# A change to a kernel

A Trainium2 kernel in Tile. Each change is traced through the code before it is run; then its result is given, and at the end why.

## The inputs

From the reference program:

~~~python
D_MODEL = 2048
BATCH = 1
SEQ = 256
DEPTH = 1
FOX_HEADS = 8
FOX_HEAD_DIM = 128
FOX_WIDTH = FOX_HEADS * FOX_HEAD_DIM
NSA_HEADS = 8
NSA_KV_GROUPS = 2
NSA_HPG = NSA_HEADS // NSA_KV_GROUPS
NSA_QK_DIM = 192
NSA_V_DIM = 128
NSA_WIDTH = NSA_HEADS * NSA_V_DIM
CMP_BLOCK = 32
CMP_STRIDE = 16
CMP_HIDDEN = 256
SEL_BLOCK = 64
SEL_TOPK = 16
SEL_LOCAL = 2
FORCE_SCORE = 1.0e4
WINDOW = 512
Q_BLOCK = 128
SEL_Q_CHUNK = 32
KV_K = NSA_KV_GROUPS * NSA_QK_DIM
KV_V = NSA_KV_GROUPS * NSA_V_DIM
D_FF = -(-(8 * D_MODEL) // (3 * 256)) * 256
RMS_EPS = 1e-6
IN_SPLITS = (FOX_WIDTH, FOX_WIDTH, FOX_WIDTH, FOX_HEADS,
             NSA_HEADS * NSA_QK_DIM, KV_K, KV_V, KV_K, KV_V, KV_K, KV_V,
             3 * NSA_HEADS, D_MODEL, D_MODEL)
D_IN = sum(IN_SPLITS)
kernel_name = "hybrid_fox_nsa_gated_parallel_block"
_drawn_inputs = setup_inputs
def setup_inputs(seed: int = 0) -> dict:
    key = jax.random.key(seed)
    ks = jax.random.split(key, 24)
    f32 = jnp.float32
    L = DEPTH
    def nrm(k, shape, fan_in):
        return jax.random.normal(k, shape, f32) * fan_in ** -0.5
    def gain(k, shape):
        return 1.0 + 0.02 * jax.random.normal(k, shape, f32)
    return {
        "x": jax.random.normal(ks[0], (BATCH, SEQ, D_MODEL), f32),
        "norm_attn": gain(ks[1], (L, D_MODEL)),
        "w_in": nrm(ks[2], (L, D_MODEL, D_IN), D_MODEL),
        "fox_f_bias": 3.0 + 0.1 * jax.random.normal(ks[3], (L, FOX_HEADS), f32),
        "fox_q_gain": gain(ks[4], (L, FOX_HEAD_DIM)),
        "fox_k_gain": gain(ks[5], (L, FOX_HEAD_DIM)),
        "nsa_q_gain": gain(ks[6], (L, NSA_QK_DIM)),
        "nsa_kc_gain": gain(ks[7], (L, NSA_QK_DIM)),
        "nsa_ks_gain": gain(ks[8], (L, NSA_QK_DIM)),
        "nsa_kw_gain": gain(ks[9], (L, NSA_QK_DIM)),
        "cmp_pe_k": 0.02 * jax.random.normal(ks[10], (L, CMP_BLOCK, NSA_QK_DIM), f32),
        "cmp_w1_k": nrm(ks[11], (L, CMP_BLOCK * NSA_QK_DIM, CMP_HIDDEN), CMP_BLOCK * NSA_QK_DIM),
        "cmp_w2_k": nrm(ks[12], (L, CMP_HIDDEN, NSA_QK_DIM), CMP_HIDDEN),
        "cmp_pe_v": 0.02 * jax.random.normal(ks[13], (L, CMP_BLOCK, NSA_V_DIM), f32),
        "cmp_w1_v": nrm(ks[14], (L, CMP_BLOCK * NSA_V_DIM, CMP_HIDDEN), CMP_BLOCK * NSA_V_DIM),
        "cmp_w2_v": nrm(ks[15], (L, CMP_HIDDEN, NSA_V_DIM), CMP_HIDDEN),
        "w_up_fox": nrm(ks[16], (L, FOX_WIDTH, D_MODEL), FOX_WIDTH),
        "w_up_nsa": nrm(ks[17], (L, NSA_WIDTH, D_MODEL), NSA_WIDTH),
        "w_out": nrm(ks[18], (L, D_MODEL, D_MODEL), D_MODEL),
        "norm_ffn": gain(ks[19], (L, D_MODEL)),
        "w_ffn_gate": nrm(ks[20], (L, D_MODEL, D_FF), D_MODEL),
        "w_ffn_up": nrm(ks[21], (L, D_MODEL, D_FF), D_MODEL),
        "w_ffn_down": nrm(ks[22], (L, D_FF, D_MODEL), D_FF),
    }
def setup_inputs(seed=0):
    import zlib
    import numpy as np
    out = dict(_drawn_inputs(seed))
    spreads = {}
    factors = {'norm_attn': 6.419,
     'fox_f_bias': 4.567,
     'fox_q_gain': 8.0,
     'fox_k_gain': 8.0,
     'nsa_q_gain': 8.0,
     'nsa_kc_gain': 8.0,
     'nsa_ks_gain': 8.0,
     'nsa_kw_gain': 8.0,
     'cmp_pe_k': 8.0,
     'cmp_pe_v': 43.274,
     'norm_ffn': 4.047}
    for name, (base, spread) in spreads.items():
        noise = np.random.default_rng([zlib.crc32(name.encode()), seed]).standard_normal(out[name].shape)
        drawn = base * np.exp(spread * noise) if base else spread * noise
        out[name] = __import__('jax').numpy.asarray(drawn.astype(out[name].dtype))
    for name, factor in factors.items():
        out[name] = (out[name] * factor).astype(out[name].dtype)
    return out
~~~

## The kernel

This version passes the check below.

~~~python
from collections import deque
from contextlib import ExitStack
import concourse.bass as bass
import concourse.tile as tile
from concourse import mybir
from concourse.masks import make_identity
from concourse._compat import with_exitstack
F32 = mybir.dt.float32
F32R = mybir.dt.float32r
AF = mybir.ActivationFunctionType
ALU = mybir.AluOpType
AX = mybir.AxisListType
P = 128
D = 2048
KB = D // P
T = 256
NT = T // P
DFF = 5632
EPS = 1e-6
NEG = -1.0e30
FH, FD = 8, 128
NH, DK, DV = 8, 192, 128
NCB, STRIDE, CBLK, CHID = 15, 16, 32, 256
OFF_FQ, OFF_FK, OFF_FV, OFF_FL, OFF_NQ = 0, 1024, 2048, 3072, 3080
OFF_KC, OFF_VC, OFF_KS, OFF_VS, OFF_KW, OFF_VW = 4616, 5000, 5256, 5640, 5896, 6280
OFF_NG, OFF_GA, OFF_GB = 6536, 6560, 8608
RAW_BUFS, SPLIT_BUFS = 6, 5
LOAD_AHEAD, SPLIT_AHEAD = 8, 4
class Chunk:
    def __init__(self, src, nkb, n, mm, pre=None, done=None, need=None):
        self.src, self.nkb, self.n, self.mm = src, nkb, n, mm
        self.pre, self.done, self.need = pre, done, need
        self.raw = self.hi = self.lo = None
class Task:
    def __init__(self, gen):
        self.gen, self.wait, self.over = gen, 0, False
    def step(self):
        try:
            self.wait = next(self.gen) or 1
        except StopIteration:
            self.over = True
@with_exitstack
def hybrid_block(ctx: ExitStack, tc: tile.TileContext, x, norm_attn, w_in, fox_f_bias,
                 fox_q_gain, fox_k_gain, nsa_q_gain, nsa_kc_gain, nsa_ks_gain, nsa_kw_gain,
                 cmp_pe_k, cmp_w1_k, cmp_w2_k, cmp_pe_v, cmp_w1_v, cmp_w2_v,
                 w_up_fox, w_up_nsa, w_out, norm_ffn, w_ffn_gate, w_ffn_up, w_ffn_down, out):
    nc = tc.nc
    (x, norm_attn, w_in, fox_f_bias, fox_q_gain, fox_k_gain, nsa_q_gain, nsa_kc_gain,
     nsa_ks_gain, nsa_kw_gain, cmp_pe_k, cmp_w1_k, cmp_w2_k, cmp_pe_v, cmp_w1_v, cmp_w2_v,
     w_up_fox, w_up_nsa, w_out, norm_ffn, w_ffn_gate, w_ffn_up, w_ffn_down, out) = (
        a[0] for a in (
            x, norm_attn, w_in, fox_f_bias, fox_q_gain, fox_k_gain, nsa_q_gain, nsa_kc_gain,
            nsa_ks_gain, nsa_kw_gain, cmp_pe_k, cmp_w1_k, cmp_w2_k, cmp_pe_v, cmp_w1_v,
            cmp_w2_v, w_up_fox, w_up_nsa, w_out, norm_ffn, w_ffn_gate, w_ffn_up,
            w_ffn_down, out))
    const = ctx.enter_context(tc.tile_pool(name="const", bufs=1))
    wpool = ctx.enter_context(tc.tile_pool(name="wpool", bufs=1))
    big = ctx.enter_context(tc.tile_pool(name="big", bufs=12))
    work = ctx.enter_context(tc.tile_pool(name="work", bufs=1))
    dram = ctx.enter_context(tc.tile_pool(name="dram", bufs=1, space=bass.MemoryType.DRAM))
    psum = ctx.enter_context(tc.tile_pool(name="psum", bufs=1, space=bass.MemoryType.PSUM))
    ctx.enter_context(tc.manual_schedule())
    uid = [0]
    def nm(s):
        uid[0] += 1
        return f"{s}_{uid[0]}"
    def u8(shape, dt=F32):
        return big.tile(shape, dt, tag="u8", name=nm("u8"), bufs=12)
    def wk(shape, tag, bufs, dt=F32):
        return work.tile(shape, dt, tag=tag, name=nm(tag), bufs=bufs)
    def bank(tag):
        return psum.tile([P, 512], F32, tag=tag, name=nm(tag), bufs={"acc": 4, "S": 2, "tp": 1, "O": 1}[tag])
    xin = [u8([P, D]) for _ in range(NT)]
    for q in range(4):
        for t in range(NT):
            nc.sync.dma_start(xin[t][:, q * 512:(q + 1) * 512], x[t * P:(t + 1) * P, q * 512:(q + 1) * 512])
    vec = work.tile([46, P], F32, tag="pt", name="vec", bufs=2)
    nc.vector.memset(vec, 0.0)
    nc.scalar.dma_start(vec[0:16, :], norm_attn.rearrange("(k p) -> k p", p=P))
    nc.scalar.dma_start(vec[16:32, :], norm_ffn.rearrange("(k p) -> k p", p=P))
    row = lambda a: a.rearrange("(o p) -> o p", o=1)
    nc.scalar.dma_start(vec[32:33, :], row(fox_q_gain))
    nc.scalar.dma_start(vec[33:34, :], row(fox_k_gain))
    for j, g in enumerate((nsa_q_gain, nsa_kc_gain, nsa_ks_gain, nsa_kw_gain)):
        nc.scalar.dma_start(vec[34 + j:35 + j, :], row(g[0:P]))
        nc.scalar.dma_start(vec[38 + j:39 + j, 0:DK - P], row(g[P:DK]))
    pek = work.tile([16, 384], F32, tag="p3", name="pek", bufs=2)
    nc.scalar.dma_start(pek, cmp_pe_k.rearrange("(j i) d -> j (i d)", i=2))
    pev = work.tile([32, P], F32, tag="p3", name="pev", bufs=2)
    nc.scalar.dma_start(pev, cmp_pe_v)
    fbias = const.tile([P, FH], F32, name="fbias")
    nc.scalar.dma_start(fbias, fox_f_bias.partition_broadcast(P))
    ident = const.tile([P, P], F32, name="ident")
    make_identity(nc, ident)
    chunks = []
    tasks = []
    def spawn(gen):
        tk = Task(gen)
        tasks.append(tk)
        return tk
    def finish(tk):
        while not tk.over:
            tk.step()
        if tk in tasks:
            tasks.remove(tk)
    def slot():
        for tk in list(tasks):
            if tk.over:
                continue
            tk.wait -= 1
            if tk.wait <= 0:
                tk.step()
        tasks[:] = [tk for tk in tasks if not tk.over]
    def load(ch):
        ch.raw = wpool.tile([P, 1024], F32, tag="raw", name=nm("raw"), bufs=RAW_BUFS)
        nc.sync.dma_start(ch.raw[:, :ch.nkb * ch.n].rearrange("p (k n) -> p k n", k=ch.nkb),
                          ch.src.rearrange("(k p) n -> p k n", p=P))
    def split(ch):
        m = ch.nkb * ch.n
        hi = wpool.tile([P, 1024], F32R, tag="hi", name=nm("hi"), bufs=SPLIT_BUFS)
        lo = wpool.tile([P, 1024], F32R, tag="lo", name=nm("lo"), bufs=SPLIT_BUFS)
        nc.scalar.activation(hi[:, :m], ch.raw[:, :m], AF.Copy)
        nc.vector.tensor_tensor(lo[:, :m], ch.raw[:, :m], hi[:, :m].bitcast(F32), op=ALU.subtract)
        ch.hi = hi[:, :m].rearrange("p (k n) -> p k n", k=ch.nkb)
        ch.lo = lo[:, :m].rearrange("p (k n) -> p k n", k=ch.nkb)
    def gemm(src, c0, n, nkb, stat, done, need=None, order_last=False):
        accs = []
        res = []
        for kb0 in range(0, nkb, 2):
            first, last = kb0 == 0, kb0 + 2 >= nkb
            def pre(first=first):
                if first:
                    accs.extend(bank("acc") for _ in range(NT))
            def mm(ch, kb0=kb0, first=first, last=last):
                def one(t, j):
                    kb = kb0 + j
                    h, l = stat(kb, t, 0), stat(kb, t, 1)
                    o = accs[t][:, :n]
                    nc.tensor.matmul(o, h, ch.hi[:, j], start=first and j == 0, stop=False)
                    nc.tensor.matmul(o, h, ch.lo[:, j], start=False, stop=False)
                    nc.tensor.matmul(o, l, ch.hi[:, j], start=False, stop=last and j == 1)
                if last:
                    for t in range(NT):
                        for j in range(2):
                            one(t, j)
                else:
                    for j in range(2):
                        for t in range(NT):
                            one(t, j)
            fin = (lambda: done(accs)) if last else None
            nd = (lambda kb0=kb0: need(kb0)) if need else None
            res.append(Chunk(src[kb0 * P:(kb0 + 2) * P, c0:c0 + n], 2, n, mm, pre, fin, nd))
        return res
    vecT = const.tile([P, 46 + 48 + 32], F32, name="vecT")
    VA, VF, VQ, VK, VNA, VNB, VPK, VPV = 0, 16, 32, 33, 34, 38, 46, 94
    base = const.tile([P, 384], F32, name="base")
    maskF = const.tile([P, 384], F32, name="maskF")
    tri = const.tile([P, 256], F32, name="tri")
    slope = [2.0 ** -(h + 1) for h in range(NH)]
    nhalf = const.tile([P, 16], F32, name="nhalf")
    nc.gpsimd.memset(nhalf, -0.5)
    rx = const.tile([P, NT], F32, name="rx")
    rh = const.tile([P, NT], F32, name="rh")
    def constants():
        for o, t, n in ((0, 0, P), (P, 1, T)):
            nc.gpsimd.iota(base[:, o:o + n], pattern=[[1, n]], base=-t * P, channel_multiplier=-1,
                           allow_small_or_imprecise_dtypes=True)
            nc.gpsimd.memset(maskF[:, o:o + n], 0.0)
            for m in (base, maskF):
                nc.gpsimd.affine_select(out=m[:, o:o + n], in_=m[:, o:o + n], pattern=[[-1, n]],
                                        compare_op=ALU.is_ge, fill=NEG, base=t * P, channel_multiplier=1)
        nc.gpsimd.memset(tri, 1.0)
        nc.gpsimd.affine_select(out=tri[:, 0:P], in_=tri[:, 0:P], pattern=[[1, P]],
                                compare_op=ALU.is_ge, fill=0.0, base=0, channel_multiplier=-1)
    tp = bank("tp")
    nc.tensor.transpose(tp[:, 0:46], vec[0:46, :], ident[:46, :46])
    for y in range(3):
        nc.tensor.transpose(tp[:, VPK + 16 * y:VPK + 16 * y + 16], pek[:, y * P:(y + 1) * P], ident[:16, :16])
    nc.tensor.transpose(tp[:, VPV:VPV + 32], pev, ident[:32, :32])
    nc.vector.tensor_copy(vecT, tp[:, 0:46 + 48 + 32])
    def act_tiles(n):
        return [None] * n
    def stat_of(tiles):
        return lambda kb, t, part: tiles[kb // 4][:, part, kb % 4, t * P:(t + 1) * P]
    def transpose_gain(dst, srcs, q, gcol):
        for half in range(2):
            b = bank("tp")
            for j in range(2):
                for t in range(NT):
                    c = q * 512 + (half * 2 + j) * P
                    nc.tensor.transpose(b[:, (j * 2 + t) * P:(j * 2 + t + 1) * P], srcs[t][:, c:c + P], ident)
            for j in range(2):
                k = half * 2 + j
                g = vecT[:, gcol + q * 4 + k:gcol + q * 4 + k + 1]
                s = b[:, j * 256:(j + 1) * 256]
                nc.scalar.activation(dst[:, 0, k], s, AF.Copy, scale=g)
                nc.vector.scalar_tensor_tensor(dst[:, 1, k], s, g, dst[:, 0, k].bitcast(F32),
                                               op0=ALU.mult, op1=ALU.subtract)
    def transpose_plain(dst, srcs):
        for t in range(NT):
            b = bank("tp")
            for j in range(4):
                nc.tensor.transpose(b[:, j * P:(j + 1) * P], srcs[t][:, j * P:(j + 1) * P], ident)
            b3 = b.rearrange("p (k c) -> p k c", k=4)
            hi = dst[:, 0, :, t * P:(t + 1) * P]
            nc.scalar.activation(hi, b3, AF.Copy)
            nc.vector.tensor_tensor(dst[:, 1, :, t * P:(t + 1) * P], b3, hi.bitcast(F32), op=ALU.subtract)
    def rstd_from(dst, ssq, n):
        w = ssq.shape[-1]
        v = wk([P, 16], "sm", 12)
        nc.vector.tensor_scalar(v[:, :w], ssq, 1.0 / n, EPS, op0=ALU.mult, op1=ALU.add)
        nc.gpsimd.tensor_tensor(dst, v[:, :w], nhalf[:, :w], op=ALU.pow)
    def row_ssq(dst, src):
        junk = wk([P, 512], "qs", 4)
        nc.scalar.activation(junk[:, :src.shape[-1]], src, AF.Square, accum_out=dst)
    xT = [u8([P, 2, 4, T], F32R) for _ in range(4)]
    for q in range(4):
        transpose_gain(xT[q], xin, q, VA)
    def x_norm():
        ss = wk([P, 16], "sm", 12)
        for t in range(NT):
            for q in range(4):
                row_ssq(ss[:, t * 4 + q:t * 4 + q + 1], xin[t][:, q * 512:(q + 1) * 512])
            yield 1
        s2 = wk([P, 16], "sm", 12)
        nc.vector.tensor_reduce(s2[:, :NT], ss[:, :8].rearrange("p (t q) -> p t q", t=NT), axis=AX.X, op=ALU.add)
        rstd_from(rx, s2[:, :NT], D)
        constants()
    spawn(x_norm())
    st = {}
    def head_norm(acc, t, c0, nh, dk, scale):
        ss = wk([P, 16], "sm", 12)
        for j in range(nh):
            junk = wk([P, 512], "qs", 4)
            nc.scalar.activation(junk[:, :dk], acc[:, c0 + j * dk:c0 + (j + 1) * dk], AF.Square,
                                 scale=rx[:, t:t + 1], accum_out=ss[:, j:j + 1])
        r = wk([P, 16], "sm", 12)
        rstd_from(r[:, :nh], ss[:, :nh], dk)
        cf = wk([P, 16], "sm", 12)
        nc.vector.tensor_scalar(cf[:, :nh], r[:, :nh], rx[:, t:t + 1], float(scale), op0=ALU.mult, op1=ALU.mult)
        qs = wk([P, 512], "qs", 4)
        nc.vector.tensor_tensor(qs[:, :nh * dk].rearrange("p (h d) -> p h d", h=nh),
                                acc[:, c0:c0 + nh * dk].rearrange("p (h d) -> p h d", h=nh),
                                cf[:, :nh].unsqueeze(2).to_broadcast([P, nh, dk]), op=ALU.mult)
        return qs
    def fox_qk(accs, dst, h0, scale, gcol):
        qs = [head_norm(accs[t], t, 0, 4, FD, scale) for t in range(NT)]
        yield 2
        for t in range(NT):
            b = bank("tp")
            for j in range(4):
                nc.tensor.transpose(b[:, j * P:(j + 1) * P], qs[t][:, j * P:(j + 1) * P], ident)
            nc.scalar.activation(dst[:, h0:h0 + 4, t * P:(t + 1) * P], b.rearrange("p (h c) -> p h c", h=4),
                                 AF.Copy, scale=vecT[:, gcol:gcol + 1])
            yield 1
    def nsa_qk(accs, c0, nh, scale, gi, dsta, dstb):
        qs = [head_norm(accs[t], t, c0, nh, DK, scale) for t in range(NT)]
        yield 2
        for t in range(NT):
            b = bank("tp")
            for j in range(nh):
                nc.tensor.transpose(b[:, j * P:(j + 1) * P], qs[t][:, j * DK:j * DK + P], ident)
                nc.tensor.transpose(b[:64, (2 + j) * P:(3 + j) * P], qs[t][:, j * DK + P:(j + 1) * DK], ident)
            b3 = b.rearrange("p (h c) -> p h c", h=4)
            nc.scalar.activation(dsta(t), b3[:, :nh], AF.Copy, scale=vecT[:, VNA + gi:VNA + gi + 1])
            nc.vector.tensor_scalar(dstb(t), b3[:64, 2:2 + nh], vecT[:64, VNB + gi:VNB + gi + 1], None, op0=ALU.mult)
            yield 1
    def put(eng, dst, src, t):
        if eng == "a":
            nc.scalar.activation(dst, src, AF.Copy, scale=rx[:, t:t + 1])
        else:
            nc.vector.tensor_scalar(dst, src, rx[:, t:t + 1], None, op0=ALU.mult)
    kTa = const.tile([P, 2, 512], F32, name="kTa")
    kTb = const.tile([64, 2, 512], F32, name="kTb")
    vsw = const.tile([P, NT, 2, 2, DV], F32, name="vsw")
    def kv1(accs):
        tok = st["tok"] = u8([P, NT, 1024])
        for t in range(NT):
            put("a", tok[:, t, 0:512], accs[t], t)
            g3 = accs[t][:, 0:384].rearrange("p (g d) -> p g d", g=2)
            ext = tok[:, t, 640:896].rearrange("p (g d) -> p g d", g=2)
            put("v", ext[:, :, 0:64], g3[:, :, P:DK], t)
            put("v", ext[:, :, 64:P], g3[:, :, 0:64], t)
    def kv2(accs):
        tok = st["tok"]
        for t in range(NT):
            put("v", tok[:, t, 512:640], accs[t][:, 0:P], t)
        spawn(nsa_qk(accs, P, 2, 1.0, 2, lambda t: kTa[:, :, t * P:(t + 1) * P],
                     lambda t: kTb[:, :, t * P:(t + 1) * P]))
        st["xa"] = spawn(build_xa())
    def kv3(accs):
        for t in range(NT):
            put("v", vsw[:, t, 0].rearrange("p g d -> p (g d)"), accs[t][:, 0:256], t)
        spawn(nsa_qk(accs, 256, 1, 1.0, 3, lambda t: kTa[:, 0:1, 256 + t * P:256 + (t + 1) * P],
                     lambda t: kTb[:, 0:1, 256 + t * P:256 + (t + 1) * P]))
    def kv4(accs):
        for t in range(NT):
            put("v", vsw[:, t, 1].rearrange("p g d -> p (g d)"), accs[t][:, DK:DK + 256], t)
        st["gate"] = spawn(nsa_gates([accs[t][:, DK + 256:DK + 280] for t in range(NT)]))
        spawn(nsa_qk(accs, 0, 1, 1.0, 3, lambda t: kTa[:, 1:2, 256 + t * P:256 + (t + 1) * P],
                     lambda t: kTb[:, 1:2, 256 + t * P:256 + (t + 1) * P]))
    gcmp = const.tile([P, NT, NH], F32, name="gcmp")
    gsw = const.tile([P, NH, 4], F32, name="gsw")
    def nsa_gates(srcs):
        e = wk([P, NT, 24], "sg", 2)
        for t in range(NT):
            put("v", e[:, t], srcs[t], t)
        nc.scalar.activation(e, e, AF.Exp, scale=-1.0)
        nc.vector.tensor_scalar(e, e, 1.0, None, op0=ALU.add)
        g = wk([P, NT, 24], "sg", 2)
        nc.vector.reciprocal(g, e)
        g4 = g.rearrange("p t (h c) -> p t h c", c=3)
        nc.vector.tensor_copy(gcmp, g4[:, :, :, 0])
        for j, (t, c) in enumerate(((1, 1), (1, 2), (0, 1), (0, 2))):
            nc.vector.tensor_copy(gsw[:, :, j], g4[:, t, :, c])
        yield 1
    def build_xa():
        tok = st["tok"]
        yield 1
        tT = u8([P, 4, 2, T])
        for y in range(4):
            b = bank("tp")
            for g in range(2):
                for t in range(NT):
                    c = (g * DK, 640 + g * P, g * DK + 64, 384 + g * P)[y]
                    nc.tensor.transpose(b[:, (g * 2 + t) * P:(g * 2 + t + 1) * P], tok[:, t, c:c + P], ident)
            nc.vector.tensor_copy(tT[:, y].rearrange("p g t -> p (g t)"), b)
            yield 1
        xa = st["xa_t"] = []
        for a in range(2):
            raw = wk([P, 8, 3, 30], "p3", 2)
            for g in range(2):
                for y, lo, hi, par in ((0, 0, P, 0), (1, 0, 64, 0), (1, 64, P, 1), (2, 0, P, 1)):
                    src = tT[lo:hi, y, g].rearrange("p (n j i) -> p j n i", j=8, i=2)[:, :, a:a + 15, par]
                    pe = vecT[lo:hi, VPK + 16 * y + 8 * a:VPK + 16 * y + 8 * a + 8]
                    nc.vector.tensor_tensor(raw[lo:hi, :, y, g * 15:(g + 1) * 15], src,
                                            pe.unsqueeze(2).to_broadcast([hi - lo, 8, 15]), op=ALU.add)
            yield 1
            xt = u8([P, 24, 60], F32R)
            r2 = raw.rearrange("p j y n -> p (j y) n")
            nc.scalar.activation(xt[:, :, 0:30], r2, AF.Copy)
            nc.vector.tensor_tensor(xt[:, :, 30:60], r2, xt[:, :, 0:30].bitcast(F32), op=ALU.subtract)
            xa.append(xt)
            yield 1
        xt = u8([P, 32, 60], F32R)
        for a in range(2):
            raw = wk([P, 16, 30], "p3", 2)
            for g in range(2):
                src = tT[:, 3, g].rearrange("p (n i) -> p i n", i=16)[:, :, a:a + 15]
                pe = vecT[:, VPV + 16 * a:VPV + 16 * a + 16]
                nc.vector.tensor_tensor(raw[:, :, g * 15:(g + 1) * 15], src,
                                        pe.unsqueeze(2).to_broadcast([P, 16, 15]), op=ALU.add)
            sl = slice(16 * a, 16 * a + 16)
            nc.scalar.activation(xt[:, sl, 0:30], raw, AF.Copy)
            nc.vector.tensor_tensor(xt[:, sl, 30:60], raw, xt[:, sl, 0:30].bitcast(F32), op=ALU.subtract)
            yield 1
        xa.append(xt)
    cacc = wk([60, 2, CHID], "pt", 2)
    def cmp_chunks():
        res = []
        for which, w1, nkb in ((0, cmp_w1_k, 48), (1, cmp_w1_v, 32)):
            for kb0 in range(0, nkb, 4):
                def mm(ch, which=which, kb0=kb0):
                    xt = st["xa_t"][2] if which else st["xa_t"][kb0 // 24]
                    o = bank("O")[:60, :CHID]
                    for j in range(4):
                        s = xt[:, kb0 + j if which else (kb0 + j) % 24]
                        nc.tensor.matmul(o, s, ch.hi[:, j], start=j == 0, stop=False)
                        nc.tensor.matmul(o, s, ch.lo[:, j], start=False, stop=j == 3)
                    if kb0 == 0:
                        nc.vector.tensor_copy(cacc[:, which], o)
                    else:
                        nc.vector.tensor_tensor(cacc[:, which], o, cacc[:, which], op=ALU.add)
                last = kb0 + 4 == nkb
                fin = (lambda which=which: st.__setitem__(("cmp", which), spawn(cmp_finish(which)))) if last else None
                res.append(Chunk(w1[kb0 * P:(kb0 + 4) * P, :], 4, CHID, mm, None, fin,
                                 lambda: [st["xa"]]))
        return res
    kcTa = const.tile([P, 2, 15], F32, name="kcTa")
    kcTb = const.tile([64, 2, 15], F32, name="kcTb")
    vcg = const.tile([15, 2, DV], F32, name="vcg")
    def cmp_finish(which):
        yield 1
        b = bank("tp")
        for c in range(2):
            nc.tensor.transpose(b[:, c * 60:(c + 1) * 60], cacc[:, which, c * P:(c + 1) * P], ident[:60, :60])
        hs = wk([P, 2, 60], "qs", 4)
        nc.scalar.activation(hs.rearrange("p c n -> p (c n)"), b[:, 0:120], AF.Copy)
        pre = wk([P, 2, 30], "cs", 4)
        nc.vector.tensor_tensor(pre, hs[:, :, 0:30], hs[:, :, 30:60], op=ALU.add)
        e = wk([P, 2, 30], "cs", 4)
        nc.scalar.activation(e, pre, AF.Exp, scale=-1.0)
        nc.vector.tensor_scalar(e, e, 1.0, None, op0=ALU.add)
        rc = wk([P, 2, 30], "cs", 4)
        nc.vector.reciprocal(rc, e)
        hid = wk([P, 2, 30], "cs", 4)
        nc.vector.tensor_tensor(hid, pre, rc, op=ALU.mult)
        w2 = cmp_w2_v if which else cmp_w2_k
        nd = DV if which else DK
        wt = wk([P, 2, DK], "qs", 4)
        nc.scalar.dma_start(wt[:, :, :nd], w2.rearrange("(c p) n -> p c n", p=P))
        yield 2
        if which:
            b = bank("tp")
            for g in range(2):
                for c in range(2):
                    nc.tensor.matmul(b[:15, g * DV:(g + 1) * DV], hid[:, c, g * 15:(g + 1) * 15],
                                     wt[:, c, :DV], start=c == 0, stop=c == 1)
            nc.vector.tensor_copy(vcg.rearrange("p g d -> p (g d)"), b[:15, :2 * DV])
            return
        b = bank("tp")
        for c in range(2):
            nc.tensor.matmul(b[:30, :DK], hid[:, c], wt[:, c], start=c == 0, stop=c == 1)
        ss = wk([P, 16], "sm", 12)
        kn = wk([P, 512], "qs", 4)
        nc.vector.tensor_copy(kn[:30, :DK], b[:30, :DK])
        junk = wk([P, 512], "qs", 4)
        nc.scalar.activation(junk[:30, :DK], kn[:30, :DK], AF.Square, accum_out=ss[:30, 0:1])
        nc.vector.tensor_scalar(ss[:30, 1:2], ss[:30, 0:1], 1.0 / DK, EPS, op0=ALU.mult, op1=ALU.add)
        nc.gpsimd.tensor_tensor(ss[:30, 2:3], ss[:30, 1:2], nhalf[:30, 0:1], op=ALU.pow)
        nc.vector.tensor_scalar(kn[:30, :DK], kn[:30, :DK], ss[:30, 2:3], None, op0=ALU.mult)
        yield 2
        b = bank("tp")
        nc.tensor.transpose(b[:, 0:30], kn[:30, 0:P], ident[:30, :30])
        nc.tensor.transpose(b[:64, 32:62], kn[:30, P:DK], ident[:30, :30])
        nc.vector.tensor_scalar(kcTa.rearrange("p g n -> p (g n)"), b[:, 0:30], vecT[:, VNA + 1:VNA + 2],
                                None, op0=ALU.mult)
        nc.vector.tensor_scalar(kcTb.rearrange("p g n -> p (g n)"), b[:64, 32:62], vecT[:64, VNB + 1:VNB + 2],
                                None, op0=ALU.mult)
    cq = const.tile([P, NT, FH], F32, name="cq")
    def fox_decay(srcs):
        z = wk([P, NT, FH], "fd", 8)
        for t in range(NT):
            nc.vector.scalar_tensor_tensor(z[:, t], srcs[t], rx[:, t:t + 1], fbias, op0=ALU.mult, op1=ALU.add)
        az = wk([P, NT, FH], "fd", 8)
        nc.vector.scalar_tensor_tensor(az, z, -1.0, z, op0=ALU.mult, op1=ALU.max)
        u = wk([P, NT, FH], "fd", 8)
        nc.scalar.activation(u, az, AF.Exp, scale=-1.0)
        d = wk([P, NT, FH], "fd", 8)
        nc.vector.tensor_scalar(d, u, 2.0, None, op0=ALU.add)
        s = wk([P, NT, FH], "fd", 8)
        nc.vector.reciprocal(s, d)
        nc.vector.tensor_tensor(s, s, u, op=ALU.mult)
        s2 = wk([P, NT, FH], "fd", 8)
        nc.vector.tensor_tensor(s2, s, s, op=ALU.mult)
        yield 1
        p = wk([P, NT, FH], "fd", 8)
        nc.vector.tensor_scalar(p, s2, 2.0 / 19, 2.0 / 17, op0=ALU.mult, op1=ALU.add)
        for k in range(15, 0, -2):
            nc.vector.tensor_tensor(p, p, s2, op=ALU.mult)
            nc.vector.tensor_scalar(p, p, 2.0 / k, None, op0=ALU.add)
        nc.vector.tensor_tensor(p, p, s, op=ALU.mult)
        lf = wk([P, NT, FH], "fd", 8)
        nc.vector.scalar_tensor_tensor(lf, z, 0.0, p, op0=ALU.min, op1=ALU.subtract)
        yield 2
        b = bank("tp")
        nc.tensor.matmul(b[:FH, 0:T], lf[:, 0], tri, start=True, stop=False)
        nc.tensor.matmul(b[:FH, P:T], lf[:, 1], tri[:, 0:P], start=False, stop=True)
        nc.tensor.matmul(b[:, 256:264], tri[:, 0:P], lf[:, 0], start=True, stop=True)
        nc.tensor.matmul(b[:, 264:272], tri[:, P:T], lf[:, 0], start=True, stop=False)
        nc.tensor.matmul(b[:, 264:272], tri[:, 0:P], lf[:, 1], start=False, stop=True)
        nct = wk([FH, T], "qs", 4)
        nc.vector.tensor_scalar(nct, b[:FH, 0:T], -1.0, None, op0=ALU.mult)
        nc.vector.tensor_copy(cq.rearrange("p t h -> p (t h)"), b[:, 256:272])
        cd = dram.tile([FH, T], F32, name="cd")
        nc.scalar.dma_start(cd, nct)
        st["cbc"] = u8([P, FH, T])
        nc.scalar.dma_start(st["cbc"], cd.partition_broadcast(P))
    def softmax_parts(parts, coef):
        n = len(parts)
        mx = wk([P, 4], "mx", 4)
        sm = wk([P, 4], "mx", 4)
        for j, (s, b, o) in enumerate(parts):
            nc.vector.tensor_tensor_reduce(out=o, in0=s, in1=b, scale=-1.0, scalar=3.0e38, op0=ALU.add,
                                           op1=ALU.min, accum_out=mx[:, j:j + 1])
            nc.scalar.activation(o, o, AF.Exp, bias=mx[:, j:j + 1], scale=-1.0, accum_out=sm[:, j:j + 1])
        nc.vector.tensor_scalar(sm[:, :n], sm[:, :n], 1e-30, None, op0=ALU.max)
        rc = wk([P, 4], "mx", 4)
        nc.vector.reciprocal(rc[:, :n], sm[:, :n])
        if coef is not None:
            nc.vector.tensor_tensor(rc[:, :n], rc[:, :n], coef, op=ALU.mult)
        for j, (s, b, o) in enumerate(parts):
            nc.vector.tensor_scalar(o, o, rc[:, j:j + 1], None, op0=ALU.mult)
    def put_oT(dst, h, o):
        nc.scalar.activation(dst[0][:, h], o[:, :T], AF.Copy)
        nc.vector.tensor_tensor(dst[1][:, h], o[:, :T], dst[0][:, h].bitcast(F32), op=ALU.subtract)
    def fox_attention():
        qT, kT, v, cbc = st["fqT"], st["fkT"], st["fv"], st["cbc"]
        oT = st["oTf"] = [u8([P, FH, T], F32R) for _ in range(2)]
        pb, pt = {}, {}
        for s in range(FH + 2):
            h = s - 2
            if h >= 0:
                o = bank("O")
                nc.tensor.matmul(o[:, 0:T], v[:, 0, h * FD:(h + 1) * FD], pt[h][:, 0:T], start=True, stop=False)
                nc.tensor.matmul(o[:, P:T], v[:, 1, h * FD:(h + 1) * FD], pt[h][:, T:384], start=False, stop=True)
                put_oT(oT, h, o)
            h = s - 1
            if 0 <= h < FH:
                b = bank("tp")
                for j in range(3):
                    nc.tensor.transpose(b[:, j * P:(j + 1) * P], pb[h][:, j * P:(j + 1) * P], ident)
                pt[h] = wk([P, 1024], "pt", 2)
                nc.vector.tensor_copy(pt[h][:, 0:384], b[:, 0:384])
            h = s
            if h < FH:
                bf = wk([P, 384], "bias", 1)
                nc.vector.scalar_tensor_tensor(bf[:, 0:P], cbc[:, h, 0:P], cq[:, 0, h:h + 1], maskF[:, 0:P],
                                               op0=ALU.add, op1=ALU.add)
                nc.vector.scalar_tensor_tensor(bf[:, P:384], cbc[:, h], cq[:, 1, h:h + 1], maskF[:, P:384],
                                               op0=ALU.add, op1=ALU.add)
                sc = bank("S")
                nc.tensor.matmul(sc[:, 0:P], qT[:, h, 0:P], kT[:, h, 0:P], start=True, stop=True)
                nc.tensor.matmul(sc[:, P:384], qT[:, h, P:T], kT[:, h, 0:T], start=True, stop=True)
                pb[h] = wk([P, 768], "p3", 2)
                softmax_parts([(sc[:, P:384], bf[:, P:384], pb[h][:, P:384]),
                               (sc[:, 0:P], bf[:, 0:P], pb[h][:, 0:P])], None)
            yield 3
    pc = const.tile([P, NT, NH, NCB], F32, name="pc")
    def nsa_compressed():
        qa, qb = st["nqa"], st["nqb"]
        bc = wk([P, NT, NCB], "bc", 1)
        mk = wk([P, NT, NCB], "bm", 1)
        nc.gpsimd.iota(bc, pattern=[[-P, NT], [STRIDE, NCB]], base=CBLK - 1, channel_multiplier=-1,
                       allow_small_or_imprecise_dtypes=True)
        nc.gpsimd.memset(mk, 1.0)
        nc.gpsimd.affine_select(out=mk, in_=mk, pattern=[[P, NT], [-STRIDE, NCB]], compare_op=ALU.is_ge,
                                fill=0.0, base=-(CBLK - 1), channel_multiplier=1)
        nc.gpsimd.affine_select(out=bc, in_=bc, pattern=[[P, NT], [-STRIDE, NCB]], compare_op=ALU.is_ge,
                                fill=NEG, base=-(CBLK - 1), channel_multiplier=1)
        b = bank("S")
        b4 = b[:, 0:NT * NH * NCB].rearrange("p (t h n) -> p t h n", t=NT, h=NH)
        for t in range(NT):
            for h in range(NH):
                g = h // 4
                nc.tensor.matmul(b4[:, t, h], qa[:, h, t * P:(t + 1) * P], kcTa[:, g], start=True, stop=False)
                nc.tensor.matmul(b4[:, t, h], qb[:, h, t * P:(t + 1) * P], kcTb[:, g], start=False, stop=True)
        for h in range(NH):
            nc.vector.scalar_tensor_tensor(pc[:, :, h], bc, slope[h], b4[:, :, h], op0=ALU.mult, op1=ALU.add)
        yield 1
        mx = wk([P, NT, NH], "fd", 8)
        nc.vector.tensor_reduce(mx, pc, axis=AX.X, op=ALU.max)
        bb = [P, NT, NH, NCB]
        nc.vector.tensor_tensor(pc, pc, mx.unsqueeze(3).to_broadcast(bb), op=ALU.subtract)
        nc.scalar.activation(pc, pc, AF.Exp)
        nc.vector.tensor_tensor(pc, pc, mk.unsqueeze(2).to_broadcast(bb), op=ALU.mult)
        sm = wk([P, NT, NH], "fd", 8)
        nc.vector.tensor_reduce(sm, pc, axis=AX.X, op=ALU.add)
        nc.vector.tensor_scalar(sm, sm, 1e-30, None, op0=ALU.max)
        rc = wk([P, NT, NH], "fd", 8)
        nc.vector.reciprocal(rc, sm)
        nc.vector.tensor_tensor(rc, rc, gcmp, op=ALU.mult)
        nc.vector.tensor_tensor(pc, pc, rc.unsqueeze(3).to_broadcast(bb), op=ALU.mult)
    def nsa_attention():
        qa, qb = st["nqa"], st["nqb"]
        yield from nsa_compressed()
        yield 1
        oT = st["oTn"] = [u8([P, NH, T], F32R) for _ in range(2)]
        pb, pt = {}, {}
        for s in range(NH + 2):
            h = s - 2
            if h >= 0:
                g = h // 4
                o = bank("O")
                p = pt[h]
                nc.tensor.matmul(o[:, 0:T], vsw[:, 0, 0, g], p[:, 0:T], start=True, stop=False)
                nc.tensor.matmul(o[:, 0:T], vsw[:, 0, 1, g], p[:, T:2 * T], start=False, stop=False)
                nc.tensor.matmul(o[:, 0:T], vcg[:, g], p[:NCB, 768:1024], start=False, stop=False)
                nc.tensor.matmul(o[:, P:T], vsw[:, 1, 0, g], p[:, 512:640], start=False, stop=False)
                nc.tensor.matmul(o[:, P:T], vsw[:, 1, 1, g], p[:, 640:768], start=False, stop=True)
                put_oT(oT, h, o)
            h = s - 1
            if 0 <= h < NH:
                pt[h] = wk([P, 1024], "pt", 2)
                b = bank("tp")
                for j, c in enumerate((512, 0, 640, 256)):
                    nc.tensor.transpose(b[:, j * P:(j + 1) * P], pb[h][:, c:c + P], ident)
                nc.scalar.activation(pt[h][:, 0:512], b, AF.Copy)
                b = bank("tp")
                for j, c in enumerate((P, 384)):
                    nc.tensor.transpose(b[:, j * P:(j + 1) * P], pb[h][:, c:c + P], ident)
                for t in range(NT):
                    nc.tensor.transpose(b[:NCB, 256 + t * P:256 + (t + 1) * P], pc[:, t, h], ident)
                nc.vector.tensor_copy(pt[h][:, 512:768], b[:, 0:256])
                nc.vector.tensor_copy(pt[h][:NCB, 768:1024], b[:NCB, 256:512])
            h = s
            if h < NH:
                g = h // 4
                bf = wk([P, 384], "bias", 1)
                nc.scalar.activation(bf, base, AF.Copy, scale=slope[h])
                k0a = kTa[:, g].rearrange("p (b k) -> p b k", b=2)[:, :, 0:P]
                k0b = kTb[:, g].rearrange("p (b k) -> p b k", b=2)[:, :, 0:P]
                s1 = bank("S")
                nc.tensor.matmul(s1, qa[:, h, P:T], kTa[:, g], start=True, stop=False)
                nc.tensor.matmul(s1, qb[:, h, P:T], kTb[:, g], start=False, stop=True)
                s0 = bank("S")
                s03 = s0[:, 0:256].rearrange("p (b k) -> p b k", b=2)
                nc.tensor.matmul(s03, qa[:, h, 0:P], k0a, start=True, stop=False)
                nc.tensor.matmul(s03, qb[:, h, 0:P], k0b, start=False, stop=True)
                p = pb[h] = wk([P, 768], "p3", 2)
                softmax_parts([(s1[:, 0:256], bf[:, P:384], p[:, 0:256]),
                               (s1[:, 256:512], bf[:, P:384], p[:, 256:512]),
                               (s0[:, 0:P], bf[:, 0:P], p[:, 512:640]),
                               (s0[:, P:256], bf[:, 0:P], p[:, 640:768])], gsw[:, h])
            yield 3
    def fox_evac(key, gcol, h0, scale):
        def done(accs):
            if key not in st:
                st[key] = u8([P, FH, T])
            st.setdefault("qk", []).append(spawn(fox_qk(accs, st[key], h0, scale, gcol)))
        return done
    def fv_evac(c0):
        def done(accs):
            if "fv" not in st:
                st["fv"] = u8([P, NT, 1024])
            for t in range(NT):
                put("av"[t], st["fv"][:, t, c0:c0 + 512], accs[t], t)
        return done
    def nq_evac(h0, c0):
        def done(accs):
            if "nqa" not in st:
                st["nqa"] = u8([P, NH, T])
                st["nqb"] = u8([64, NH, T])
            if c0:
                st["decay"] = spawn(fox_decay([accs[t][:, 0:8] for t in range(NT)]))
            st.setdefault("nq", []).append(spawn(nsa_qk(
                accs, c0, 2, DK ** -0.5, 0, lambda t: st["nqa"][:, h0:h0 + 2, t * P:(t + 1) * P],
                lambda t: st["nqb"][:, h0:h0 + 2, t * P:(t + 1) * P])))
        return done
    sx = stat_of(xT)
    def proj(c0, n, done, **kw):
        return gemm(w_in, c0, n, KB, sx, done, **kw)
    stream = []
    stream += proj(OFF_KC, 512, kv1) + proj(OFF_KC + 512, 512, kv2)
    mid = []
    for i in range(2):
        mid += proj(OFF_FQ + 512 * i, 512, fox_evac("fqT", VQ, 4 * i, FD ** -0.5))
    for i in range(2):
        mid += proj(OFF_FK + 512 * i, 512, fox_evac("fkT", VK, 4 * i, 1.0))
    mid += proj(OFF_FL, 8 + 2 * DK, nq_evac(0, 8))
    for i in range(2):
        mid += proj(OFF_FV + 512 * i, 512, fv_evac(512 * i))
    cq_chunks = deque(cmp_chunks())
    for i, ch in enumerate(mid):
        stream.append(ch)
        if i >= 16 and i % 2 and cq_chunks:
            stream.append(cq_chunks.popleft())
    stream += list(cq_chunks)
    def start_fox(accs_done):
        def done(accs):
            accs_done(accs)
            for tk in st["qk"] + [st["decay"]]:
                finish(tk)
            st["fox"] = spawn(fox_attention())
        return done
    stream[-1].done, prev_done = None, stream[-1].done
    def mid_end():
        if prev_done:
            prev_done()
        for tk in st["qk"] + [st["decay"]]:
            finish(tk)
        st["fox"] = spawn(fox_attention())
    stream[-1].done = mid_end
    stream += proj(OFF_VS, 448, kv3) + proj(OFF_KW + DK, 472, kv4)
    for i in range(1, 4):
        done = nq_evac(2 * i, 0)
        if i == 3:
            def done(accs, f=done):
                f(accs)
                st["nsa_ready"] = True
        stream += proj(OFF_NQ + 384 * i, 384, done)
    ga = []
    def ga_evac(i):
        def done(accs):
            if i == 0:
                ga.extend(u8([P, D]) for _ in range(NT))
                for tk in st["nq"] + [st["gate"], st["cmp", 0], st["cmp", 1], st["fox"]]:
                    finish(tk)
                st["nsa"] = spawn(nsa_attention())
            for t in range(NT):
                put("av"[t], ga[t][:, i * 512:(i + 1) * 512], accs[t], t)
            if i == 3:
                for t in range(NT):
                    nc.scalar.activation(ga[t], ga[t], AF.Sigmoid)
        return done
    for i in range(4):
        stream += proj(OFF_GA + 512 * i, 512, ga_evac(i))
    def up_a_evac(i):
        def done(accs):
            sl = slice(i * 512, (i + 1) * 512)
            for t in range(NT):
                nc.vector.tensor_tensor(ga[t][:, sl], accs[t], ga[t][:, sl], op=ALU.mult)
        return done
    def stat_o(key):
        return lambda kb, t, part: st[key][part][:, kb, t * P:(t + 1) * P]
    for i in range(4):
        stream += gemm(w_up_fox, i * 512, 512, 8, stat_o("oTf"), up_a_evac(i))
    mT = [None] * 4
    mtask = {}
    def gb_evac(i):
        def done(accs):
            st["gb"] = []
            for t in range(NT):
                g = wk([P, 512], "qs", 4)
                nc.scalar.activation(g, accs[t], AF.Sigmoid, scale=rx[:, t:t + 1])
                st["gb"].append(g)
        return done
    def merge(i, gb, ms):
        yield 1
        mT[i] = u8([P, 2, 4, T], F32R)
        transpose_plain(mT[i], ms)
    def up_b_evac(i):
        def done(accs):
            ms = []
            for t in range(NT):
                m = st["gb"][t]
                nc.vector.tensor_tensor(m, accs[t], m, op=ALU.mult)
                nc.vector.tensor_tensor(m, m, ga[t][:, i * 512:(i + 1) * 512], op=ALU.add)
                ms.append(m)
            mtask[i] = spawn(merge(i, st["gb"], ms))
        return done
    for i in range(4):
        stream += proj(OFF_GB + 512 * i, 512, gb_evac(i))
        stream += gemm(w_up_nsa, i * 512, 512, 8, stat_o("oTn"), up_b_evac(i),
                       need=lambda kb0: [st["nsa"]])
    hs = []
    hT = [None] * 4
    htask = {}
    hss = const.tile([P, NT, 4], F32, name="hss")
    xre = {}
    def load_xre(i):
        xre[i] = [wk([P, 512], "qs", 4) for _ in range(NT)]
        for t in range(NT):
            nc.scalar.dma_start(xre[i][t], x[t * P:(t + 1) * P, i * 512:(i + 1) * 512])
    def h_tail(i):
        yield 1
        hT[i] = u8([P, 2, 4, T], F32R)
        transpose_gain(hT[i], hs, i, VF)
    def out_evac(i):
        def done(accs):
            if i == 0:
                hs.extend(u8([P, D]) for _ in range(NT))
            sl = slice(i * 512, (i + 1) * 512)
            load_xre(i)
            for t in range(NT):
                nc.vector.tensor_tensor(hs[t][:, sl], accs[t], xre[i][t], op=ALU.add)
                row_ssq(hss[:, t, i:i + 1], hs[t][:, sl])
            if i == 3:
                s2 = wk([P, 16], "sm", 12)
                nc.vector.tensor_reduce(s2[:, :NT], hss, axis=AX.X, op=ALU.add)
                rstd_from(rh, s2[:, :NT], D)
            htask[i] = spawn(h_tail(i))
        return done
    for i in range(4):
        stream += gemm(w_out, i * 512, 512, KB, stat_of(mT), out_evac(i),
                       need=lambda kb0: [mtask[kb0 // 4]])
    hid = [None] * 11
    ftask = {}
    def gate_evac(f):
        def done(accs):
            st["fg"] = []
            for t in range(NT):
                g = wk([P, 512], "qs", 4)
                nc.scalar.activation(g, accs[t], AF.Silu, scale=rh[:, t:t + 1])
                st["fg"].append(g)
        return done
    def hid_tail(f, gs):
        yield 1
        hid[f] = u8([P, 2, 4, T], F32R)
        transpose_plain(hid[f], gs)
    def up_evac(f):
        def done(accs):
            gs = st["fg"]
            for t in range(NT):
                nc.vector.scalar_tensor_tensor(gs[t], accs[t], rh[:, t:t + 1], gs[t], op0=ALU.mult, op1=ALU.mult)
            ftask[f] = spawn(hid_tail(f, gs))
        return done
    def down_evac(i, final):
        def done(accs):
            sl = slice(i * 512, (i + 1) * 512)
            for t in range(NT):
                nc.vector.tensor_tensor(hs[t][:, sl], accs[t], hs[t][:, sl], op=ALU.add)
                if final:
                    nc.sync.dma_start(out[t * P:(t + 1) * P, sl], hs[t][:, sl])
        return done
    sh = stat_of(hT)
    for f0, f1 in ((0, 6), (6, 11)):
        for f in range(f0, f1):
            nd = lambda kb0: [htask[kb0 // 4]]
            stream += gemm(w_ffn_gate, f * 512, 512, KB, sh, gate_evac(f), need=nd)
            stream += gemm(w_ffn_up, f * 512, 512, KB, sh, up_evac(f), need=nd)
        for i in range(4):
            stream += gemm(w_ffn_down[f0 * 512:f1 * 512, :], i * 512, 512, (f1 - f0) * 4,
                           lambda kb, t, part, f0=f0: hid[f0 + kb // 4][:, part, kb % 4, t * P:(t + 1) * P],
                           down_evac(i, f1 == 11), need=lambda kb0, f0=f0: [ftask[f0 + kb0 // 4]])
    nload = nsplit = 0
    for i, ch in enumerate(stream):
        while nload < min(i + LOAD_AHEAD, len(stream)):
            if nload - nsplit >= RAW_BUFS:
                if nsplit <= min(i + SPLIT_AHEAD, len(stream) - 1):
                    split(stream[nsplit])
                    nsplit += 1
                    continue
                break
            load(stream[nload])
            nload += 1
        while nsplit <= min(i + SPLIT_AHEAD, len(stream) - 1):
            split(stream[nsplit])
            nsplit += 1
        if ch.need:
            for tk in ch.need():
                finish(tk)
        if ch.pre:
            ch.pre()
        ch.mm(ch)
        if ch.done:
            ch.done()
        ch.raw = ch.hi = ch.lo = None
        slot()
    while tasks:
        slot()
_INS = ["x", "norm_attn", "w_in", "fox_f_bias", "fox_q_gain", "fox_k_gain", "nsa_q_gain", "nsa_kc_gain",
        "nsa_ks_gain", "nsa_kw_gain", "cmp_pe_k", "cmp_w1_k", "cmp_w2_k", "cmp_pe_v", "cmp_w1_v",
        "cmp_w2_v", "w_up_fox", "w_up_nsa", "w_out", "norm_ffn", "w_ffn_gate", "w_ffn_up", "w_ffn_down"]
_OUTS = [((1, 256, 2048), "float32")]
def kernel(**inputs):
    import numpy as _np
    import concourse.bacc as _bacc
    import concourse.tile as _tile
    from concourse import mybir as _mybir
    from concourse.bass_utils import run_bass_kernel_spmd as _run
    nc = _bacc.Bacc("TRN2", target_bir_lowering=False, num_devices=1)
    arrays, args = {}, []
    for name in _INS:
        a = _np.ascontiguousarray(inputs[name])
        arrays[f"in_{name}_dram"] = a
        args.append(nc.dram_tensor(f"in_{name}_dram", a.shape, _mybir.dt.from_np(a.dtype), kind="ExternalInput").ap())
    for i, (shape, dtype) in enumerate(_OUTS):
        dt = _mybir.dt.from_np(_np.dtype(dtype))
        args.append(nc.dram_tensor(f"out_{i}_dram", shape, dt, kind="ExternalOutput").ap())
    with _tile.TileContext(nc) as tc:
        hybrid_block(tc, *args)
    r = _run(nc, [arrays], core_ids=[0])
    got = tuple(r.results[0][f"out_{i}_dram"] for i in range(len(_OUTS)))
    return got[0]
~~~

## The check

Each version is built for the chip and then run in the instruction-level simulator with its race detector on. The run must end, and the outputs must be finite and agree with the reference within bounds. A version can fail by a data race, a semaphore race, a deadlock, NaN or inf, wrong values, a read of memory that it has not written, or a refusal by the build. The simulator fills memory that was never written with NaN and refuses most reads of bytes that still belong to an earlier tile. Tile gives a tile its slot at its first write; tiles of one tag take their slots in the order in which the code first writes them, while other ready work may be reordered; a deadlock over slots is found when the kernel is built.

## Change 1, to the kernel above

~~~diff
--- before.py
+++ after.py
@@ -69,14 +69,16 @@
     def wk(shape, tag, bufs, dt=F32):
         return work.tile(shape, dt, tag=tag, name=nm(tag), bufs=bufs)
     def bank(tag):
-        return psum.tile([P, 512], F32, tag=tag, name=nm(tag), bufs={"acc": 4, "S": 2, "tp": 1, "O": 1}[tag])
+        tag = "acc" if tag == "acc" else "m"
+        return psum.tile([P, 512], F32, tag=tag, name=nm(tag), bufs=4)
     xin = [u8([P, D]) for _ in range(NT)]
-    for q in range(4):
+    def load_x(q):
         for t in range(NT):
             nc.sync.dma_start(xin[t][:, q * 512:(q + 1) * 512], x[t * P:(t + 1) * P, q * 512:(q + 1) * 512])
+    vna = work.tile([16, P], F32, tag="pt", name="vna", bufs=2)
+    nc.scalar.dma_start(vna, norm_attn.rearrange("(k p) -> k p", p=P))
     vec = work.tile([46, P], F32, tag="pt", name="vec", bufs=2)
     nc.vector.memset(vec, 0.0)
-    nc.scalar.dma_start(vec[0:16, :], norm_attn.rearrange("(k p) -> k p", p=P))
     nc.scalar.dma_start(vec[16:32, :], norm_ffn.rearrange("(k p) -> k p", p=P))
     row = lambda a: a.rearrange("(o p) -> o p", o=1)
     nc.scalar.dma_start(vec[32:33, :], row(fox_q_gain))
@@ -173,11 +175,15 @@
         nc.gpsimd.affine_select(out=tri[:, 0:P], in_=tri[:, 0:P], pattern=[[1, P]],
                                 compare_op=ALU.is_ge, fill=0.0, base=0, channel_multiplier=-1)
     tp = bank("tp")
-    nc.tensor.transpose(tp[:, 0:46], vec[0:46, :], ident[:46, :46])
-    for y in range(3):
-        nc.tensor.transpose(tp[:, VPK + 16 * y:VPK + 16 * y + 16], pek[:, y * P:(y + 1) * P], ident[:16, :16])
-    nc.tensor.transpose(tp[:, VPV:VPV + 32], pev, ident[:32, :32])
-    nc.vector.tensor_copy(vecT, tp[:, 0:46 + 48 + 32])
+    nc.tensor.transpose(tp[:, 0:16], vna, ident[:16, :16])
+    nc.vector.tensor_copy(vecT[:, 0:16], tp[:, 0:16])
+    def vectors():
+        tp = bank("tp")
+        nc.tensor.transpose(tp[:, 0:46], vec[0:46, :], ident[:46, :46])
+        for y in range(3):
+            nc.tensor.transpose(tp[:, VPK + 16 * y:VPK + 16 * y + 16], pek[:, y * P:(y + 1) * P], ident[:16, :16])
+        nc.tensor.transpose(tp[:, VPV:VPV + 32], pev, ident[:32, :32])
+        nc.vector.tensor_copy(vecT[:, 16:126], tp[:, 16:126])
     def act_tiles(n):
         return [None] * n
     def stat_of(tiles):
@@ -205,6 +211,7 @@
             hi = dst[:, 0, :, t * P:(t + 1) * P]
             nc.scalar.activation(hi, b3, AF.Copy)
             nc.vector.tensor_tensor(dst[:, 1, :, t * P:(t + 1) * P], b3, hi.bitcast(F32), op=ALU.subtract)
+            yield 1
     def rstd_from(dst, ssq, n):
         w = ssq.shape[-1]
         v = wk([P, 16], "sm", 12)
@@ -214,9 +221,9 @@
         junk = wk([P, 512], "qs", 4)
         nc.scalar.activation(junk[:, :src.shape[-1]], src, AF.Square, accum_out=dst)
     xT = [u8([P, 2, 4, T], F32R) for _ in range(4)]
-    for q in range(4):
-        transpose_gain(xT[q], xin, q, VA)
     def x_norm():
+        yield 9
+        vectors()
         ss = wk([P, 16], "sm", 12)
         for t in range(NT):
             for q in range(4):
@@ -630,8 +637,12 @@
     sx = stat_of(xT)
     def proj(c0, n, done, **kw):
         return gemm(w_in, c0, n, KB, sx, done, **kw)
+    def x_part(kb0):
+        if kb0 % 4 == 0:
+            transpose_gain(xT[kb0 // 4], xin, kb0 // 4, VA)
+        return []
     stream = []
-    stream += proj(OFF_KC, 512, kv1) + proj(OFF_KC + 512, 512, kv2)
+    stream += proj(OFF_KC, 512, kv1, need=x_part) + proj(OFF_KC + 512, 512, kv2)
     mid = []
     for i in range(2):
         mid += proj(OFF_FQ + 512 * i, 512, fox_evac("fqT", VQ, 4 * i, FD ** -0.5))
@@ -708,7 +719,7 @@
     def merge(i, gb, ms):
         yield 1
         mT[i] = u8([P, 2, 4, T], F32R)
-        transpose_plain(mT[i], ms)
+        yield from transpose_plain(mT[i], ms)
     def up_b_evac(i):
         def done(accs):
             ms = []
@@ -767,7 +778,7 @@
     def hid_tail(f, gs):
         yield 1
         hid[f] = u8([P, 2, 4, T], F32R)
-        transpose_plain(hid[f], gs)
+        yield from transpose_plain(hid[f], gs)
     def up_evac(f):
         def done(accs):
             gs = st["fg"]
@@ -802,6 +813,8 @@
                     nsplit += 1
                     continue
                 break
+            if nload < 8 and nload % 2 == 0:
+                load_x(nload // 2)
             load(stream[nload])
             nload += 1
         while nsplit <= min(i + SPLIT_AHEAD, len(stream) - 1):
~~~

### Trace

1. The hunks in order.
 - `bank` folds "S", "tp" and "O" into tag "m" with `bufs=4`; "acc" keeps 4.
 - The x loads move into `load_x(q)`. A new tile `vna` [16,128] in tag "pt" takes `norm_attn`, and `vec[0:16]` keeps its memset.
 - `vecT[:, 0:16]` comes from `vna`; columns 16:126 come from a new function `vectors()`.
 - `transpose_plain` becomes a generator (`yield 1` per t).
 - The up-front `transpose_gain` loop goes; `x_norm` now begins with `yield 9` and `vectors()`.
 - `x_part` becomes the `need` of the first projection and issues `transpose_gain` when `kb0 % 4 == 0`.
 - `merge` and `hid_tail` use `yield from`.
 - The load loop calls `load_x(nload // 2)` for even `nload < 8`.

2. Banks. Before: 4 + 2 + 1 + 1 = 8. After: 4 + 4 = 8. Each tile is [128,512] F32, 2 KiB, one bank, so space is unchanged. Can the merged rotation block? The most "m" tiles open at once come from `nsa_attention`, where `s1` and `s0` are both live until `softmax_parts` reads them. Every other helper fills its bank and issues its reader before asking for the next. In `transpose_plain` the activation and the subtraction that read `b3` precede the new `yield 1`, so no bank stays half used over a yield. Closed.

3. Tag "pt", two slots. The first-write order is now `vna`, `vec`, `cacc`, `pt[0]`, and so on. `cacc` needs the slot of `vna`, whose only reader is the transpose into `tp[:, 0:16]`, issued before the stream. `pt[0]` needs the slot of `vec`, read last in `vectors()`, long before `fox_attention`. No reader lies behind a writer that waits for it.

4. `vec` and `vecT`. Rows 0:16 of `vec` are zero through `nc.vector.memset(vec, 0.0)`, so the 46-row transpose reads written bytes. `vecT[:, 16:126]` takes `tp[:, 16:126]`, written by columns 0:46, 46:94 and 94:126. `transpose_gain(..., VA)` needs columns 0..15 only, and those exist from the early copy. Columns 32 and up are first read by `nsa_qk` and `build_xa`, spawned in `kv2`, whose last chunk is 15.

5. x loads. At i=0 the loop runs until nload = 8. nload = 0, 2, 4 call `load_x(0..2)`. At nload = 6, `nload - nsplit` is 6 = `RAW_BUFS`, so `split(stream[0])` runs, then `load_x(3)` and the load. At nload = 7 chunk 1 is split, then chunk 7 is loaded. All four quarters are issued before the first `ch.need()`. `x_part` runs at kb0 = 0, 4, 8, 12, which are chunks 0, 2, 4, 6, and `stat` for chunk i reads `tiles[kb // 4]` with kb = 2i, 2i+1. Chunks 0 and 1 use xT[0]; chunks 6 and 7 use xT[3]. Every part is written before it is read. The lambda `need(kb0)` returns `[]`, over which the loop is legal.

6. Who writes `rx`, and when? Its writer is `rstd_from(rx, s2[:, :NT], D)` in `x_norm`, after `yield 9` and two `yield 1`. `Task` starts with `wait = 0`. The slot after chunk 0 makes it -1, so `step` runs to `yield 9` and wait = 9. The slots after chunks 1, 2, ..., 8 leave 8, 7, ..., 1. The slot after chunk 9 gives 0: `vectors()` and the t=0 squares run, then `yield 1`. The slot after chunk 10 does t=1. The slot after chunk 11 does the reduce, `rstd_from(rx, ...)` and `constants()`.

7. When is `rx` first read? `gemm` with nkb = 16 runs `range(0, nkb, 2)`, giving 8 chunks, kb0 = 0..14. The first projection is therefore chunks 0..7, and `fin` sits on chunk 7. At i=7 `ch.done()` calls `kv1(accs)`, whose first instruction is `put("a", tok[:, t, 0:512], accs[t], t)`, that is `nc.scalar.activation(dst, src, AF.Copy, scale=rx[:, t:t + 1])`. Only the slots after chunks 0..6 have run by then, and the task's wait is 3.

8. Could something else advance `x_norm` first? `finish` is called for tasks returned by `ch.need()` and inside named evacuations. `x_part` returns `[]`; chunk 7's own `need(14)` does nothing. The handle from `spawn(x_norm())` is not kept, and `kv1` calls no `finish`. In the code before the change the same task stepped after chunks 0, 1 and 2, so `rx` was written four chunks before chunk 7 finished. The new `yield 9` moves it to after chunk 11.

9. Does the framework order the read behind the later write? Dependencies are tracked from accesses as they are traced. A read traced before any write of `rx` has no producer; the later write can only be ordered after the read. `rx` is a `const` tile with `bufs=1`, and no memset fills it. The `put("v", ...)` lines in `kv1` read `rx` too. The eight reads of `rx` columns in `kv1` thus name bytes never written, and the tile does not even have a slot at that point, as a slot is given at the first write. This holds on every schedule.

10. Remaining places. `kv2` at chunk 15 comes after chunk 11, so `rx`, `tri` and `maskF` are fine there. `transpose_plain` now spreads over two slots: `mtask` and `ftask` are finished through `need` before mT or hid is read. The "qs" tiles held by `merge` are free two or three chunks after `up_b_evac`, while the next `gb_evac` comes eight chunks later; for i=3 the `need` at kb0 = 12 finishes it before `out_evac(0)`. For "u8", xin (2), xT (4) and tok (1) make 7 of 12 slots before `x_norm` completes. No further fault.

11. Weighing. Everything else closes; the banks, "pt" order, x loads and `vecT` split are sound. The one fault is certain: `kv1` at chunk 7 uses `rx`, which `x_norm` writes only in the slot after chunk 11. The forecast is a read of memory never written, met before any NaN could reach a later value.

Verdict before the run: it reads memory that it has not written, or goes out of bounds (chance of passing: 3 in 100).

### Result

The version read memory that it had not written, or went out of bounds.

~~~text
RuntimeError: Attempt to read data for sbuf tensor rx_108 (id: 19) accessed memory that's uninitialized
~~~

## Trying a fix

Steps 6 to 9 found this: `rx_108` is the tile `rx`, read by the `put` lines of `kv1` at chunk 7 but written after chunk 11. `yield 9` is the fault. `yield 4` puts the write after chunk 6, the latest slot in time.

~~~diff
--- before.py
+++ after.py
@@ -223,5 +223,5 @@
     xT = [u8([P, 2, 4, T], F32R) for _ in range(4)]
     def x_norm():
-        yield 9
+        yield 4
         vectors()
         ss = wk([P, 16], "sm", 12)
~~~

The task now runs `vectors()` and the t=0 squares after chunk 4, the t=1 squares after chunk 5, and `rstd_from(rx, ...)` after chunk 6, ahead of `kv1`. All x quarters are loaded at i=0. No tile is added: the banks stay at 8, and `vec` frees its "pt" slot earlier. The merged "m" banks and the split `transpose_plain` have not yet run this far, a small remaining risk. Chance of passing: 92 in 100.

The patched version passed the check.

The run confirms that `rx` is now written in time and that the whole changed kernel passes; it was not run on a chip, and no hunk was tested alone. The patch cures the fault. It gives up five chunks of the delay: `vectors()` follows chunk 4 instead of 9, `constants()` chunk 6 instead of 11. No slot is spare, and `kv1` still rests on a count, as the handle from `spawn(x_norm())` is not kept.

## Why change 1 failed

The deciding rule is how the framework traces the code, and the run agrees: a generator's write exists only once its step is traced, and a later write is ordered behind the read. Before the change, only the shortness of the task's waits protected `kv1`: with two `yield 1` steps the write fell after chunk 2. On hardware the same order would likely give wrong values, with `tok` scaled by whatever the memory held (inferred, not run).

The trace in hindsight. Steps 6 and 7 decided it, and both hold. Two counts are false. Step 8 says "`rx` was written four chunks before chunk 7 finished": it was written in the slot after chunk 2, and chunks 3 to 7 follow, so five. Step 9 speaks of "eight reads of `rx` columns in `kv1`": three `put` calls for each of two t make six. Neither touches the cause. Step 9's remark that the tile has no slot at that point is not shown by the message, which says only that the memory is uninitialized. The pass of the patched version, in which only the wait count differs, agrees with the slot count of step 6, though a shorter wait would place the write before `kv1` too.

To carry over. When a change adds or alters a wait in a cooperative task, or moves a read of what the task writes, count the slots to the write of each tile and compare with the point at which the first read of that tile is traced, be it in an evacuation, a matmul or another task.
